# Two-layer block with two attention branches, spatial gating and merged output

A Trainium2 kernel in raw Bass, and a series of changes to it. Each change is traced through the code, then its result is given.

The kernel runs `DEPTH` layers over five 128-token tiles, with projections, two attention branches, a spatial gating branch, gates and an output projection. In the projections and gates each fp32 operand is split into a high and a low part, and such a product is three tensor-engine matmuls. The units in `SPLIT_UNITS` pass through a three-slot `raw` ring into the four-slot `w_hi` and `w_lo` rings. The tensor, scalar and vector engines walk the same list `ORDER`, and `bank_plan` assigns PSUM banks to stages in advance, with `FORMER` naming the stages whose drain must come first. Semaphore counts such as `filled`, `drained`, `w_ready` and `merged` order the engines within a layer.

## The inputs

The reference program's inputs, by name, type and shape:

~~~text
x_prompt: float32 [1, 128, 1024]
x_sample: float32 [1, 512, 1024]
cache_a_k: float32 [1, 2, 128, 2, 64]
cache_a_v: float32 [1, 2, 128, 2, 64]
cache_b_k: float32 [1, 2, 128, 2, 64]
cache_b_v: float32 [1, 2, 128, 2, 64]
c: float32 [1, 1024]
c_ctx: float32 [1024]
w_mod: float32 [2, 1024, 3072]
b_mod: float32 [2, 3072]
w_in: float32 [2, 1024, 4096]
q_norm: float32 [2, 64]
k_norm: float32 [2, 64]
sink: float32 [2, 8]
sgu_g: float32 [2, 512]
sgu_b: float32 [2, 512]
w_spatial: float32 [2, 4, 128, 128]
b_spatial: float32 [2, 4, 128]
w_proj_a: float32 [2, 512, 1024]
w_proj_b: float32 [2, 512, 1024]
w_proj_c: float32 [2, 512, 1024]
w_gate: float32 [2, 1024, 3072]
b_gate: float32 [2, 3072]
w_out: float32 [2, 1024, 1024]
ln_g: float32 [2, 1024]
ln_b: float32 [2, 1024]
~~~

## The kernel

This version passes the check below. Parts that the changes do not touch are left out, as marked.

~~~python
from contextlib import ExitStack
import numpy as np
import concourse.bass as bass
from concourse import mybir
P = 128
F32 = mybir.dt.float32
F32R = mybir.dt.float32r
ALU = mybir.AluOpType
ACT = mybir.ActivationFunctionType
AX = mybir.AxisListType
D = 1024
DEPTH = 2
T = 5
TOK = T * P
HALF = TOK // 2
HD = 64
NKV = 2
GRP = 4
KT_D = D // P
BW = 512
KT_B = BW // P
COLS = 256
UK = 4
RAW = 3
RING = 4
EPS = 1e-6
ALPHA = (2 * DEPTH) ** 0.25
NEG = -1e30
CACHE = T
UNIT = 1024
BANKS = 8
IN_GROUPS = {"q_a": (0, 512), "kv_a": (512, 256), "g_a": (768, 512),
             "q_b": (1280, 512), "kv_b": (1792, 256), "g_b": (2048, 512),
             "u_c": (2560, 512), "v_c": (3072, 512), "g_c": (3584, 512)}
QUERY_TILES = (1, 2, 3, 4, 0)
HEADS = NKV * GRP
def key_slots(branch, tile):
    if tile == 0:
        return [(0, None)]
    if branch == "a":
        return [(s, None) for s in (1, 2, 3, 4, CACHE)]
    band = [(s, {-1: "before", 0: None, 1: "after"}[s - tile]) for s in (tile - 1, tile, tile + 1) if 1 <= s < T]
    return band + [(CACHE, None)]
def layer_order():
    order, units, split_units, uses, last_use = [], [], [], {}, {}
    waiting, turned = [], []
    def use(kind, index, rows, col, width):
        mine = []
        nk = UNIT // width
        for k0 in range(0, rows, nk):
            units.append((kind, index, k0, nk, col, width))
            mine.append(len(split_units))
            split_units.append(len(units) - 1)
        return mine
    def evacuate(n):
        for _ in range(min(n, len(waiting))):
            name, t = waiting.pop(0)
            order.append(("in", name, t))
            turned.append((name, t))
    def turn(n):
        for _ in range(min(n, len(turned))):
            name, t = turned.pop(0)
            br = name[-1]
            if name.startswith("kv"):
                order.append(("kt", br, t))
                if t == T - 1:
                    order.append(("kt", br, CACHE))
            if name.startswith("q"):
                order.extend([("qt", br, kv, t) for kv in range(NKV)])
    def dense(name, heavy):
        col, width = IN_GROUPS[name]
        mine = use("in", 0, KT_D, col, width)
        uses[name] = mine
        for n, u in enumerate(mine):
            evacuate(3 if n == 0 else 1)
            order.append(("mm", name, n))
            last_use[u] = ("mm", name, n) if u != mine[-1] else ("in", name, 1)
            turn((2, 1, 2, 0)[n])
        waiting.extend((name, t) for t in range(T))
        if not heavy:
            turn(T)
            evacuate(T)
            turned.clear()
    def flush():
        while waiting or turned:
            evacuate(1)
            turn(1)
    def attention(br):
        n = HEADS * T
        order.extend([("s", br, 0), ("s", br, 1)])
        for i in range(n + 3):
            if i < n:
                order.append(("pt", br, i))
            if i + 2 < n:
                order.append(("s", br, i + 2))
            if 1 <= i <= n:
                order.append(("pv", br, i - 1))
            if i >= GRP + 1 and (i - 2) % GRP == GRP - 1:
                order.append(("ot", br, (i - 2) // GRP))
    def gates(r):
        for g in range(D // COLS):
            gate = use("gate", 0, KT_D, r * D + g * COLS, COLS)
            proj = use("proj", r, KT_B, g * COLS, COLS)
            for j in (2 * g, 2 * g + 1):
                uses[("z", r, j)] = gate
                uses[("y", r, j)] = proj
            if (r, g) == (2, D // COLS - 1):
                order.extend([("z", r, 2 * g), ("bc", 7 + g), ("z", r, 2 * g + 1)])
                order.extend([("m", j) for j in range(2 * g)])
                order.extend([("y", r, 2 * g), ("y", r, 2 * g + 1)])
            else:
                order.append(("z", r, 2 * g))
                if r == 2 and g:
                    order.append(("bc", 7 + g))
                order.extend([("y", r, 2 * g), ("z", r, 2 * g + 1), ("y", r, 2 * g + 1)])
            for u in gate:
                last_use[u] = ("z", r, 2 * g + 1)
            for u in proj:
                last_use[u] = ("y", r, 2 * g + 1)
            if r == 2:
                order.append(("mod", 8 + g))
    for b in range(8):
        units.extend([("mod", 0, 0, UK, b * COLS, COLS), ("mod", 0, UK, UK, b * COLS, COLS)])
        order.append(("mod", b))
    order.append(("cols",))
    order.extend([("h", j) for j in range(KT_D)])
    for r, br in enumerate("ab"):
        dense("kv_" + br, True)
        dense("q_" + br, True)
        dense("g_" + br, False)
        flush()
        attention(br)
        gates(r)
    for name in ("v_c", "g_c", "u_c"):
        dense(name, False)
    flush()
    for g in range(KT_B):
        order.append(("mix", g))
        if g:
            order.append(("ct", g - 1))
    order.append(("ct", KT_B - 1))
    gates(2)
    order.extend([("m", j) for j in range(KT_D - 2, KT_D)] + [("bc", 11)])
    uses["out0"] = use("out", 0, KT_D, 0, 512)
    uses["out1"] = use("out", 0, KT_D, 512, 512)
    for n, u in enumerate(uses["out0"]):
        order.append(("mm", "out0", n))
        last_use[u] = ("mm", "out0", n) if u != uses["out0"][-1] else ("out", 0, 1)
    order.extend([("out", 0, t) for t in range(T)] + [("out", 1, t) for t in range(T)])
    after = {}
    for n in range(RING, len(split_units)):
        after.setdefault(last_use[n - RING], []).append(n)
    for n, e in enumerate([("cols",), ("cols",), ("h", 3), ("h", 5), ("h", 7)][:RING]):
        after.setdefault(e, []).append(n)
    full = []
    for e in order:
        full.append(e)
        full.extend(("split", n) for n in after.get(e, []))
    return full, units, split_units, uses, last_use
ORDER, UNITS, SPLIT_UNITS, USES, LAST_USE = layer_order()
def bank_plan():
    place, former, count, holder = {}, {}, [0] * BANKS, [None] * BANKS
    taken, busy, clock = [-1] * BANKS, {}, 0
    def take(stage, banks, first=None, hold=False):
        nonlocal clock
        clock += 1
        if first is None:
            options = [b for b in range(0, BANKS, banks) if not any(b + i in busy.values() for i in range(banks))]
            first = min(options, key=lambda b: max(taken[b:b + banks]))
        if hold:
            busy[stage] = first
        place[stage] = (first, count[first])
        count[first] += 1
        former[stage] = sorted({holder[b] for b in range(first, first + banks)} - {None}, key=str)
        for b in range(first, first + banks):
            holder[b] = stage
            taken[b] = clock
    for e in ORDER:
        kind = e[0]
        if e in busy:
            clock += 1
            taken[busy.pop(e)] = clock
        if kind in ("mod", "bc", "kt", "qt"):
            take(e, 1)
        elif kind in ("cols", "h", "z", "y", "mix", "ct"):
            take(e, 2)
        elif kind == "mm" and e[2] == 0:
            for t in range(T):
                take(("out", 0, t) if e[1] == "out0" else ("in", e[1], t), 1, hold=True)
        elif kind == "out" and e[1] == 1:
            take(e, 1)
        elif kind == "s":
            take(e, 2, 2 * (e[2] % 2))
        elif kind == "ot":
            holder[6 + e[2] % 2] = e
    return place, former
PLACE, FORMER = bank_plan()
def build(nc, a, outs):
    with ExitStack() as ctx:
        def sb(name, shape, dt=F32):
            return ctx.enter_context(nc.sbuf_tensor(name, shape, dt))
        def sem(name):
            return ctx.enter_context(nc.semaphore(name))
        x = sb("x", [P, T, D])
        h_hi, h_lo = sb("h_hi", [P, KT_D, TOK], F32R), sb("h_lo", [P, KT_D, TOK], F32R)
        o_hi, o_lo = sb("o_hi", [P, KT_B, TOK], F32R), sb("o_lo", [P, KT_B, TOK], F32R)
        w_hi, w_lo = sb("w_hi", [P, RING, UNIT], F32R), sb("w_lo", [P, RING, UNIT], F32R)
# ... lines 208 to 211 left out
        pick = sb("pick", [P, 2, P])
        silu_c = sb("silu_c", [P, KT_D, 32])
        c_in = sb("c_in", [P, 2, KT_D])
        rope = sb("rope", [P, T - 1, 2, HD])
        norm = sb("norm", [P, 2, 2, HD])
        table = sb("table", [P, 2, T - 1, 2, HD])
        sink = sb("sink", [P, 2 * GRP])
        b_mod_col = sb("b_mod_col", [P, 2 * KT_D])
        b_gate_col = sb("b_gate_col", [P, 3 * KT_D])
        b_sp_col = sb("b_sp_col", [P, KT_B])
        w_sp_t = sb("w_sp_t", [P, KT_B, P])
        cache_k = sb("cache_k", [P, 2, NKV, 2, HD])
        k_st = sb("k_st", [P, 3, NKV, 2, HD])
        cache_v = sb("cache_v", [P, 2, P])
        ada = sb("ada", [P, 2 * KT_D, 2])
        bn = sb("bn", [P, T, 2, 6])
        mv = sb("mv", [P, T, 2])
# ... lines 229 to 240 left out
        MERGE = 20480
        ARENA = 59904
        sb("phase_memory", [P, (MERGE + ARENA + 64) // 4])
        def at(name, offset, shape, dt=F32):
            size = int(np.prod(shape[1:])) * 4
            assert offset + size <= MERGE + ARENA, name
            return nc.alloc_sbuf_tensor_at(name, shape, dt, offset=at0 + offset)
# ... lines 248 to 278 left out
        ps = ctx.enter_context(nc.psum_tensor("ps", [P, BANKS, 512], F32))
        def slot(b, banks=2):
            return ps[:, b:b + banks, :].rearrange("p b n -> p (b n)")
# ... lines 282 to 285 left out
        late = sem("late")
        ends = sem("ends")
        raw_full = [sem(f"raw_full{i}") for i in range(RAW)]
        mod_half = sem("mod_half")
        modg_in = sem("modg_in")
        hi_made = sem("hi_made")
        w_ready = sem("w_ready")
        filled = [sem(f"filled{i}") for i in range(BANKS)]
        drained = [sem(f"drained{i}") for i in range(BANKS)]
        w_used = sem("w_used")
        var_ready, rstd_ready = sem("var_ready"), sem("rstd_ready")
        xn_ready, hh_ready, h_ready = sem("xn_ready"), sem("hh_ready"), sem("h_ready")
        wsp_ready = sem("wsp_ready")
        sq_ready, staged = sem("sq_ready"), sem("staged")
        t_hi = sem("t_hi")
        nm_ready = sem("nm_ready")
        sink_exp = sem("sink_exp")
        p_turned = sem("p_turned")
        pt_a, pt_b = sem("pt_a"), sem("pt_b")
        o_full, o_used = sem("o_full"), sem("o_used")
        og_ready, ot_full, ot_done = sem("og_ready"), sem("ot_full"), sem("ot_done")
        vn_ready = sem("vn_ready")
        merged = sem("merged")
        m_hi, m_ready = sem("m_hi"), sem("m_ready")
        nmr_ready, x_normed, x_scaled, x_done = (sem(n) for n in ("nmr_ready", "x_normed", "x_scaled", "x_done"))
        state_out = sem("state_out")
        pe_step, act_step, dve_step, pool_step = (sem(n) for n in ("pe_step", "act_step", "dve_step", "pool_step"))
        final = sem("final")
        per_layer = [w_used, params, late, ends, *raw_full, mod_half, modg_in, hi_made, w_ready, *filled, *drained, var_ready,
                     rstd_ready, xn_ready, hh_ready, h_ready, wsp_ready, sq_ready, staged, t_hi, nm_ready,
                     sink_exp, p_turned, pt_a, pt_b, o_full, o_used, og_ready, ot_full, ot_done, vn_ready,
                     merged, m_hi, m_ready, nmr_ready, x_normed, x_scaled,
                     x_done, state_out, pe_step, act_step, dve_step, pool_step]
        class Tally:
            def __init__(self, eng, step):
                self.eng, self.step, self.n = eng, step, {}
            def did(self, instruction, semaphore=None):
                s = semaphore or self.step
                instruction.then_inc(s, 1)
                self.n[s.name] = self.n.get(s.name, 0) + 1
                return s, self.n[s.name]
            def count(self, semaphore):
                return self.n.get(semaphore.name, 0)
        def wait_filled(eng, stage):
            s, k = PLACE[stage]
            eng.wait_ge(filled[s], k + 1)
            return s
        def wait_drained(eng, stage):
            s, k = PLACE[stage]
            eng.wait_ge(drained[s], k + 1)
        def raw_at(n):
            return n % RAW, 16 * (n // RAW + 1)
        with nc.Block() as block:
            @block.sync
            def _(sp):
                sp.dma_start(x[:, 0, :], a["x_prompt"][0]).then_inc(loaded, 16)
                for t in range(1, T):
                    sp.dma_start(x[:, t, :], a["x_sample"][0, (t - 1) * P:t * P, :]).then_inc(loaded, 16)
            @block.scalar
            def _(act):
                act.dma_start(c_in[:, 0, :], a["c_ctx"].rearrange("(j p) -> p j", p=P), allow_slow_non_contiguous=True).then_inc(setup, 16)
                act.dma_start(c_in[:, 1, :], a["c"][0].rearrange("(j p) -> p j", p=P), allow_slow_non_contiguous=True).then_inc(setup, 16)
                act.dma_start(rope[:, :, :, :], a["rope"]).then_inc(loaded, 16)
                act.wait_ge(setup, 32)
                act.wait_ge(consts, 1)
                act.activation(silu_c[:, :, 0:2], c_in[:, :, :].rearrange("p s j -> p j s"), ACT.Silu).then_inc(act_step, 1)
                act.wait_ge(act_step, 1)
            @block.gpsimd
            def _(pool):
                mine = [0]
                def step(ins):
                    mine[0] += 1
                    ins.then_inc(consts, 1)
                    pool.wait_ge(consts, mine[0])
                step(pool.memset(silu_c[:, :, :], 0.0))
                step(pool.memset(minus_half[:, :], -0.5))
# ... lines 362 to 375 left out
            def _(dve):
                dve.wait_ge(consts, 16)
                dve.tensor_copy(ident_r[:, :], ident[:, :]).then_inc(dve_step, 1)
                dve.tensor_copy(mask_r[:, :, :].rearrange("p s n -> p (s n)"), hf[:, 0, 0:2 * P]).then_inc(dve_step, 1)
                dve.wait_ge(dve_step, 2)
        with nc.Fori(0, DEPTH) as layer:
# ... lines 382 to 386 left out
            N_UNITS_MAIN = len(UNITS)
            def of_layer(name):
                src = a[name]
                return src[(bass.ds(layer, 1),) + (slice(None),) * (len(src.shape) - 1)]
            def unit_source(kind, index, k0, nk, col, width):
                w = w_of[(kind, index) if kind == "proj" else kind]
                rows = w[bass.ds(layer, 1), k0 * P:(k0 + nk) * P, col:col + width]
                return rows.rearrange("a (k p) n -> p (a k) n", p=P)
            with nc.Block() as block:
                def normalise(act, tally, t):
                    act.wait_ge(nmr_ready, t + 1)
                    tally.did(act.activation(x[:, t, :], x[:, t, :], ACT.Identity, bias=nmr[:, t:t + 1],
                                             scale=rstd[:, t:t + 1]), x_normed)
                def apply_ln_g(dve, did, t):
                    dve.wait_ge(x_normed, t + 1)
                    did(dve.tensor_tensor(x[:, t, :], x[:, t, :], ln_g_bc[:, :], ALU.mult), x_scaled)
                def add_ln_b(pool, did, t):
                    pool.wait_ge(x_scaled, t + 1)
                    did(pool.tensor_tensor(x[:, t, :], x[:, t, :], ln_b_bc[:, :], ALU.add), x_done)
                    if t == T - 1:
                        pool.wait_ge(x_done, T)
                @block.sync
                def _(sp):
# ... lines 410 to 423 left out
                def _(pe):
                    tally = Tally(pe, pe_step)
                    def begin(stage):
                        for f in FORMER[stage]:
                            if f[0] == "ot":
                                pe.wait_ge(ot_done, TILE_NO[f[1:]] + 1)
                            else:
                                wait_drained(pe, f)
                        return PLACE[stage][0]
                    def split_product(out, st_hi, st_lo, mv_hi, mv_lo, start, stop):
                        pe.matmul(out, st_hi, mv_hi, start=start, stop=False)
                        pe.matmul(out, st_hi, mv_lo, start=False, stop=False)
                        return pe.matmul(out, st_lo, mv_hi, start=False, stop=stop)
                    def ring(u, k):
                        width = UNITS[SPLIT_UNITS[u]][5]
                        cols = slice(k * width, (k + 1) * width)
                        return w_hi[:, u % RING, cols], w_lo[:, u % RING, cols]
                    def tile_product(stage, u, k_first, ready):
                        _, _, _, nk, _, width = UNITS[SPLIT_UNITS[u]]
                        t, b = stage[2], PLACE[stage][0]
                        for k in range(nk):
                            kk = k_first + k
                            if ready is not None:
                                pe.wait_ge(ready, kk + 1)
                            wh, wl = ring(u, k)
                            tok = slice(t * P, (t + 1) * P)
                            last = split_product(ps[:, b, 0:width], h_hi[:, kk, tok], h_lo[:, kk, tok], wh, wl,
                                                 kk == 0, kk == KT_D - 1)
                        return last
# ... lines 453 to 468 left out
                    def channel_rows(stage, act_hi, act_lo, kt):
# ... lines 470 to 473 left out
                        for k in range(kt):
                            if j % 2 == 0 and k % UK == 0:
                                pe.wait_ge(w_ready, mine[k // UK] + 1)
                            wh, wl = ring(mine[k // UK], k % UK)
                            for part, (w, acts) in enumerate(((wh, act_hi), (wh, act_lo), (wl, act_hi))):
# ... lines 479 to 483 left out
                    for e in ORDER:
# ... lines 485 to 579 left out
                        elif kind == "pt":
# ... lines 581 to 584 left out
                            if na:
                                pe.wait_ge(pt_a, na)
                            if nb:
                                pe.wait_ge(pt_b, nb)
                            first = pt_split(len(keys))
                            for n in range(len(keys)):
# ... lines 591 to 594 left out
                        elif kind == "pv":
# ... lines 596 to 598 left out
                            na, nb = PT_COUNT[(br, i)]
                            pe.wait_ge(pt_a, na + 1)
                            if len(keys) > pt_split(len(keys)):
                                pe.wait_ge(pt_b, nb + 1)
                            o = TILE_NO[(br, i // GRP)]
                            if hh == 0 and o >= 2:
                                pe.wait_ge(ot_done, o - 1)
                            for n, (ks, _) in enumerate(keys):
                                v = cache_v[:, "ab".index(br), kv * HD:(kv + 1) * HD] if ks == CACHE \
# ... lines 608 to 611 left out
                        elif kind == "ot":
                            o = TILE_NO[e[1:]]
                            pe.wait_ge(og_ready, o + 1)
                            for c in range(2):
                                last = pe.transpose(ps[:, 6 + o % 2, c * P:(c + 1) * P],
# ... lines 617 to 620 left out
                        elif kind == "y":
                            if e[2] == 0:
                                if e[1] < 2:
                                    pe.wait_ge(ot_done, TILE_NO[("ab"[e[1]], NKV * T - 1)] + 1)
                                else:
                                    for g in range(KT_B):
                                        wait_drained(pe, ("ct", g))
                            channel_rows(e, o_hi, o_lo, KT_B)
                        elif kind == "mix":
                            g = e[1]
                            s = begin(e)
                            pe.wait_ge(vn_ready, T)
                            pe.matmul(slot(s)[:, 0:4 * P], w_sp_t[:, g, :], vn[:, 0:4, g * P:(g + 1) * P],
                                      start=True, stop=True)
# ... lines 635 to 637 left out
                        elif kind == "ct":
# ... lines 639 to 644 left out
                            tally.did(last, filled[s])
                        elif kind == "out" and e[1] == 1:
                            begin(e)
                            for n, u in enumerate(USES["out1"]):
                                if e[2] == 0:
                                    pe.wait_ge(w_ready, u + 1)
                                last = tile_product(e, u, n * UNITS[SPLIT_UNITS[u]][3], None)
                            tally.did(last, filled[PLACE[e][0]])
                @block.scalar
                def _(act):
                    tally = Tally(act, act_step)
                    def load(sm, dst, src, by_element=False):
                        act.dma_start(dst, src, allow_slow_non_contiguous=by_element).then_inc(sm, 16)
# ... lines 658 to 660 left out
                        row = of_layer(name)
                        load(params, norm[:, n, 0, :], row.to_broadcast([P, HD]))
                        load(params, norm[:, n, 1, 0:HD // 2], row[:, HD // 2:HD].to_broadcast([P, HD // 2]))
                        load(params, norm[:, n, 1, HD // 2:HD], row[:, 0:HD // 2].to_broadcast([P, HD // 2]))
                    load(params, sink[:, :], of_layer("sink").to_broadcast([P, 2 * GRP]))
                    for n, br in enumerate("ab"):
                        keys = a[f"cache_{br}_k"][0, bass.ds(layer, 1)].rearrange("a p h d -> p (a h) d")
                        vs = a[f"cache_{br}_v"][0, bass.ds(layer, 1)].rearrange("a p h d -> p (a h d)")
                        for dup in range(2):
                            load(params, cache_k[:, n, :, dup, :], keys)
                        load(params, cache_v[:, n, :], vs)
                    load(params, b_gate_col[:, :], of_layer("b_gate").rearrange("a (j p) -> p (a j)", p=P), True)
                    load(params, b_sp_col[:, :], of_layer("b_spatial").rearrange("a g p -> p (a g)"), True)
                    def split_hi(n):
                        m = SPLIT_UNITS[n]
                        r, full = raw_at(m)
                        act.wait_ge(raw_full[r], full)
                        if n >= RING:
                            last = LAST_USE[n - RING]
                            if last in W_USED_NO:
                                act.wait_ge(w_used, W_USED_NO[last])
                            elif last[0] in ("in", "out") and last[1] != 1:
                                wait_filled(act, last[:2] + (T - 1,))
                            else:
                                wait_filled(act, last)
                        tally.did(act.activation(w_hi[:, n % RING, :], raw[:, r, :], ACT.Copy), hi_made)
                    pt_b_done = 0
                    for e in ORDER:
                        kind = e[0]
                        if kind == "split":
                            split_hi(e[1])
                        elif kind == "mod" and e[1] >= 8:
                            g = e[1] - 8
                            if g < 3:
                                wait_filled(act, e)
                                for half in range(2):
                                    load(modg_in, mod_raw[:, half, :, :],
                                         unit_source("mod", 0, half * UK, UK, (9 + g) * COLS, COLS))
                        elif kind == "h":
                            wait_drained(act, e)
                            tally.did(act.activation(h_hi[:, e[1], :], hf[:, e[1] % 2, :], ACT.Copy), hh_ready)
                        elif kind == "in":
                            _, name, t = e
                            if name in ("kv_a", "q_a"):
# ... lines 705 to 739 left out
                        elif kind == "s":
# ... lines 741 to 745 left out
                            if i >= 2:
                                act.wait_ge(p_turned, u - 1)
                            c = u % 8
                            tally.did(act.activation(prob[:, i % 2, 0:n], slot(s)[:, 0:n], ACT.Exp,
                                                     bias=neg_top[:, c:c + 1], accum_out=psums[:, c:c + 1]), drained[s])
                            if br == "b":
                                head = i % HEADS
                                tally.did(act.activation(psink[:, c:c + 1], sink[:, head:head + 1], ACT.Exp,
                                                         bias=neg_top[:, c:c + 1]), sink_exp)
                        elif kind == "pt":
                            _, br, i = e
                            nk = len(key_slots(br, QUERY_TILES[i // HEADS]))
                            first = pt_split(nk)
                            if nk > first:
                                u = UNIT_NO[(br, i)]
                                act.wait_ge(p_turned, u + 1)
                                if i >= 2:
                                    act.wait_ge(o_full, u - 1)
                                tally.did(act.activation(prob_t[:, i % 2, first:nk, :].rearrange("p k n -> p (k n)"),
                                                         ps[:, 5, 0:(nk - first) * P], ACT.Copy), pt_b)
                        elif kind == "ot":
                            _, br, j = e
                            o = TILE_NO[(br, j)]
                            t, kv = QUERY_TILES[j // NKV], j % NKV
                            act.wait_ge(ot_full, o + 1)
                            tally.did(act.activation(o_hi[:, 2 * kv:2 * kv + 2, t * P:(t + 1) * P],
                                                     ps[:, 6 + o % 2, 0:2 * P].rearrange("p (c n) -> p c n", c=2), ACT.Copy),
                                      t_hi)
                        elif kind == "z":
                            _, r, j = e
                            s = wait_filled(act, e)
                            n = r * KT_D + j
                            if n >= 2:
                                wait_drained(act, ("y", (n - 2) // KT_D, (n - 2) % KT_D))
                            tally.did(act.activation(sg[:, j % 2, :].rearrange("p (b n) -> p b n", b=2),
                                                     ps[:, s:s + 2, 0:HALF], ACT.Sigmoid,
                                                     bias=b_gate_col[:, n:n + 1]), drained[s])
                            if r == 2 and j == 0:
                                for half in range(2):
                                    load(modg_in, mod_raw[:, half, :, :], unit_source("mod", 0, half * UK, UK, 8 * COLS, COLS))
                                load(ends, b_modg_bc[:, :], of_layer("b_mod")[:, 2 * D:3 * D].to_broadcast([P, D]))
                                load(ends, ln_g_bc[:, :], of_layer("ln_g").to_broadcast([P, D]))
                                load(ends, ln_b_bc[:, :], of_layer("ln_b").to_broadcast([P, D]))
                        elif kind == "ct":
                            g = e[1]
                            s = wait_filled(act, e)
                            tally.did(act.activation(o_hi[:, g, :], slot(s)[:, 0:TOK], ACT.Copy), t_hi)
                        elif kind == "m":
                            j = e[1]
                            act.wait_ge(merged, KT_D + j + 1)
                            if j == 0:
                                wait_filled(act, ("z", 2, KT_D - 1))
                            tally.did(act.activation(h_hi[:, j, :], merge[:, j, :], ACT.Copy), m_hi)
                        elif kind == "out" and e[1] == 1:
                            if e[2] >= 1:
                                normalise(act, tally, e[2] - 1)
                    normalise(act, tally, T - 1)
                    act.wait_ge(state_out, 64)
                @block.vector
                def _(dve):
                    tally = Tally(dve, dve_step)
                    did = tally.did
                    rstds = [0]
                    outs_seen = [0]
                    def after(token):
                        dve.wait_ge(*token)
                    def ask_rstd(instruction):
                        return did(instruction, var_ready)
                    def await_rstd():
                        rstds[0] += 1
                        dve.wait_ge(rstd_ready, rstds[0])
                    def moments(t, halves):
                        for n, src in enumerate(halves):
                            tok = did(dve.bn_stats(bn[:, t, n, :], src))
                        after(tok)
                        return dve.bn_aggr(mv[:, t, :], bn[:, t, 0:len(halves), :])
                    def drain(instruction, stage):
                        did(instruction, drained[PLACE[stage][0]])
                        wait_drained(dve, stage)
                    def rotate(dst, src, tab, heads, dup, stage):
# ... lines 826 to 831 left out
                        last = dve.tensor_tensor(rs[:, :, half:HD], src[:, :, 0:half],
                                                 tab[:, 1:2, half:HD].to_broadcast([P, heads, half]), ALU.mult)
                        if stage is None:
                            after(did(last))
                        else:
# ... lines 837 to 907 left out
                    for e in ORDER:
# ... lines 909 to 996 left out
                        elif kind == "pt":
                            _, br, i = e
                            first = pt_split(len(key_slots(br, QUERY_TILES[i // HEADS])))
                            u = UNIT_NO[(br, i)]
                            dve.wait_ge(p_turned, u + 1)
                            if i >= 2:
                                dve.wait_ge(o_full, u - 1)
                            did(dve.tensor_copy(prob_t[:, i % 2, 0:first, :].rearrange("p k n -> p (k n)"),
                                                ps[:, 4, 0:first * P]), pt_a)
                        elif kind == "pv" and e[2] % GRP == GRP - 1:
# ... lines 1007 to 1014 left out
                            if br == "b":
                                dve.wait_ge(sink_exp, u + 1 - SINK_FIRST)
                                after(did(dve.tensor_tensor(den, den, psink[:, c0:c0 + GRP], ALU.add)))
                            after(did(dve.reciprocal(ro, den)))
                            if o >= 2:
                                dve.wait_ge(ot_full, o - 1)
                            dve.wait_ge(o_full, u + 1)
                            dst = og[:, o % 2, :].rearrange("p (h d) -> p h d", h=GRP)
                            after(did(dve.tensor_tensor(dst, ps[:, 6 + o % 2, 0:COLS].rearrange("p (h d) -> p h d", h=GRP),
# ... lines 1024 to 1035 left out
                        elif kind == "y":
# ... lines 1037 to 1044 left out
                            else:
                                n = (r - 1) * KT_D + j
                                if n >= 2:
                                    dve.wait_ge(merged, n - 1)
                                did(dve.tensor_tensor(gy[:, j % 2, :].rearrange("p (b n) -> p b n", b=2), y, g2, ALU.mult),
                                    drained[s])
# ... lines 1051 to 1065 left out
                        elif kind == "m":
                            j = e[1]
                            dve.wait_ge(m_hi, j + 1)
                            did(dve.tensor_tensor(h_lo[:, j, :], merge[:, j, :], h_hi[:, j, :], ALU.subtract), m_ready)
                        elif kind == "out":
# ... lines 1071 to 1090 left out
                def _(pool):
# ... lines 1092 to 1094 left out
                    def root(out, src, eps):
                        asked[0] += 1
                        pool.wait_ge(var_ready, asked[0])
                        n = out.shape[-1]
                        pool.wait_ge(*did(pool.tensor_scalar(with_eps[:, 0:n], src, eps, None, ALU.add)))
                        did(pool.tensor_tensor(out, with_eps[:, 0:n], minus_half[:, 0:n], ALU.pow), rstd_ready)
                    root(rstd[:, :], rstd[:, :], EPS)
# ... lines 1102 to 1127 left out
            def _(sp):
                sp.dma_start(outs["y_prompt"][0], x[:, 0, :]).then_inc(final, 16)
                for t in range(1, T):
                    sp.dma_start(outs["y_sample"][0, (t - 1) * P:t * P, :], x[:, t, :]).then_inc(final, 16)
                sp.wait_ge(final, 16 * T)
def k_buffer(t):
    return 0 if t == 0 else 1 + (t - 1) % 2
def pt_split(n):
    return {1: 1, 3: 2, 4: 2, 5: 3}[n]
def key_runs(keys):
    runs = []
    for n, (s, _) in enumerate(keys):
        if runs and runs[-1][2] + runs[-1][1] == s * P and runs[-1][1] < 512:
            runs[-1][1] += P
        else:
            runs.append([n * P, P, s * P])
    return runs
# ... lines 1145 to 1174 left out
STAGED, SQ_NO, SQ_STAGED, T_HI_NO, UNIT_NO, TILE_NO, PT_COUNT, W_USED_NO, FORMER_OF_ATTENTION = numbers()
SINK_FIRST = UNIT_NO[("b", 0)]
PARAM_LOADS = 1 + 6 + 1 + 6 + 2
_INS = ['x_prompt', 'x_sample', 'cache_a_k', 'cache_a_v', 'cache_b_k', 'cache_b_v', 'c', 'c_ctx', 'w_mod', 'b_mod',
        'w_in', 'q_norm', 'k_norm', 'sink', 'sgu_g', 'sgu_b', 'w_spatial', 'b_spatial', 'w_proj_a', 'w_proj_b',
        'w_proj_c', 'w_gate', 'b_gate', 'w_out', 'ln_g', 'ln_b']
_OUTS = {"y_prompt": (1, P, D), "y_sample": (1, 4 * P, D), "state_a_k": (1, DEPTH, P, NKV, HD),
         "state_a_v": (1, DEPTH, P, NKV, HD), "state_b_k": (1, DEPTH, P, NKV, HD), "state_b_v": (1, DEPTH, P, NKV, HD)}
def rope_constants():
    grid_w, freqs, n = 64, HD // 4, 4 * P
    row = np.repeat(np.arange(n // grid_w, dtype=np.float32), grid_w)
    col = np.tile(np.arange(grid_w, dtype=np.float32), n // grid_w)
    inv = np.power(np.float32(10000.0), -np.arange(freqs, dtype=np.float32) / np.float32(freqs))
    ang = np.concatenate([row[:, None] * inv, col[:, None] * inv], axis=-1)
    c, s = np.cos(ang), np.sin(ang)
    both = np.stack([np.concatenate([c, c], -1), np.concatenate([-s, s], -1)], axis=1)
    return np.ascontiguousarray(both.reshape(4, P, 2, HD).transpose(1, 0, 2, 3)).astype(np.float32)
def kernel(**inputs):
# ... lines 1193 to 1197 left out
    for name in _INS:
        v = np.ascontiguousarray(inputs[name])
        arrays[f"in_{name}"] = v
        args[name] = nc.dram_tensor(f"in_{name}", v.shape, mybir.dt.from_np(v.dtype), kind="ExternalInput").ap()
    arrays["rope_table"] = rope_constants()
    args["rope"] = nc.dram_tensor("rope_table", (P, T - 1, 2, HD), F32, kind="ExternalInput").ap()
    for name, shape in _OUTS.items():
        outs[name] = nc.dram_tensor(name, shape, F32, kind="ExternalOutput").ap()
# ... lines 1206 to 1209 left out
~~~

## The check

Each version is built for the chip and then run in the instruction-level simulator with its race detector on. The run must end, and the outputs must be finite and agree with the reference within bounds. A version can fail by a data race (a PSUM bank conflict among them), a semaphore race, a deadlock, NaN or inf, wrong values, a read of memory that it has not written, or a refusal by the build. The simulator fills memory that was never written with NaN and refuses most reads of bytes that still belong to an earlier tile.

## Change 1, to the kernel above

This one passes the check and is taken as given; some later changes start from it.

~~~diff
--- before.py
+++ after.py
@@ -304,17 +304,19 @@
         pt_a, pt_b = sem("pt_a"), sem("pt_b")
         o_full, o_used = sem("o_full"), sem("o_used")
         og_ready, ot_full, ot_done = sem("og_ready"), sem("ot_full"), sem("ot_done")
-        vn_ready = sem("vn_ready")
-        merged = sem("merged")
+        vn_in, vn_ready = sem("vn_in"), sem("vn_ready")
+        mixed = sem("mixed")
+        rows_ready = sem("rows_ready")
+        gy_ready, merged = sem("gy_ready"), sem("merged")
         m_hi, m_ready = sem("m_hi"), sem("m_ready")
-        nmr_ready, x_normed, x_scaled, x_done = (sem(n) for n in ("nmr_ready", "x_normed", "x_scaled", "x_done"))
+        y_done, nmr_ready, x_normed, x_scaled, x_done = (sem(n) for n in ("y_done", "nmr_ready", "x_normed", "x_scaled", "x_done"))
         state_out = sem("state_out")
         pe_step, act_step, dve_step, pool_step = (sem(n) for n in ("pe_step", "act_step", "dve_step", "pool_step"))
         final = sem("final")
         per_layer = [w_used, params, late, ends, *raw_full, mod_half, modg_in, hi_made, w_ready, *filled, *drained, var_ready,
                      rstd_ready, xn_ready, hh_ready, h_ready, wsp_ready, sq_ready, staged, t_hi, nm_ready,
-                     sink_exp, p_turned, pt_a, pt_b, o_full, o_used, og_ready, ot_full, ot_done, vn_ready,
-                     merged, m_hi, m_ready, nmr_ready, x_normed, x_scaled,
+                     sink_exp, p_turned, pt_a, pt_b, o_full, o_used, og_ready, ot_full, ot_done, vn_in, vn_ready,
+                     mixed, rows_ready, gy_ready, merged, m_hi, m_ready, y_done, nmr_ready, x_normed, x_scaled,
                      x_done, state_out, pe_step, act_step, dve_step, pool_step]
         class Tally:
             def __init__(self, eng, step):
~~~

## Change 2, on top of change 1

~~~diff
--- before.py
+++ after.py
@@ -75,7 +75,7 @@
             evacuate(3 if n == 0 else 1)
             order.append(("mm", name, n))
             last_use[u] = ("mm", name, n) if u != mine[-1] else ("in", name, 1)
-            turn((2, 1, 2, 0)[n])
+            turn(2 if n == 0 else 1)
         waiting.extend((name, t) for t in range(T))
         if not heavy:
             turn(T)
@@ -315,8 +315,8 @@
         final = sem("final")
         per_layer = [w_used, params, late, ends, *raw_full, mod_half, modg_in, hi_made, w_ready, *filled, *drained, var_ready,
                      rstd_ready, xn_ready, hh_ready, h_ready, wsp_ready, sq_ready, staged, t_hi, nm_ready,
-                     sink_exp, p_turned, pt_a, pt_b, o_full, o_used, og_ready, ot_full, ot_done, vn_in, vn_ready,
-                     mixed, rows_ready, gy_ready, merged, m_hi, m_ready, y_done, nmr_ready, x_normed, x_scaled,
+                     sink_exp, p_turned, pt_a, pt_b, o_full, o_used, og_ready, ot_full, ot_done, vn_ready,
+                     merged, m_hi, m_ready, nmr_ready, x_normed, x_scaled,
                      x_done, state_out, pe_step, act_step, dve_step, pool_step]
         class Tally:
             def __init__(self, eng, step):
@@ -794,7 +794,7 @@
                             tally.did(act.activation(o_hi[:, g, :], slot(s)[:, 0:TOK], ACT.Copy), t_hi)
                         elif kind == "m":
                             j = e[1]
-                            act.wait_ge(merged, KT_D + j + 1)
+                            act.wait_ge(merged, 2 * KT_D + j + 1 - KT_D)
                             if j == 0:
                                 wait_filled(act, ("z", 2, KT_D - 1))
                             tally.did(act.activation(h_hi[:, j, :], merge[:, j, :], ACT.Copy), m_hi)
~~~

The change makes `dense` turn two, one, one and one tiles over its four units, takes the five recently added semaphores out of `per_layer`, and rewrites the `merged` wait value. Two things are to be checked: whether each `kt` still precedes the `in` that reuses its `k_st` buffer, and whether none of the five semaphores taken out of `per_layer` is incremented or awaited inside the layer loop.

`evacuate(3)` ahead of the first `q_a` product emits `in` for `kv_a` tiles 0, 1 and 2, and `turn` then takes 2, 1, 1 and 1. The entries run in 0, 1, 2; kt 0, 1; in 3; kt 2; in 4; kt 3; and, behind the fourth `mm`, kt 4 and `CACHE`. `k_buffer` gives tiles 0 to 4 the buffers 0, 1, 2, 1, 2. Tile 3 reuses buffer 1 behind kt 1, and tile 4 reuses buffer 2 behind kt 2. Against `(2, 1, 2, 0)` only the last tile's turn moves, behind the fourth `mm`, so the `in`, `kt` and `qt` entries keep their order. When kt 4 and `CACHE` take a bank, all five `kv_a` banks are released and `q_a` holds five of eight, so three are free.

The version it starts from gained `vn_in`, `mixed`, `rows_ready`, `gy_ready` and `y_done` only as `sem` calls and entries of `per_layer`. Taking the entries out leaves five allocated counts that nothing raises or awaits, and the other 59 stay listed. The `merged` wait is 2 * 8 + j + 1 - 8 = j + 9, which equals `KT_D + j + 1`.

Verdict: it passes the check.

Result: the version passed the check.

## Change 3, on top of change 1

~~~diff
--- before.py
+++ after.py
@@ -75,7 +75,7 @@
             evacuate(3 if n == 0 else 1)
             order.append(("mm", name, n))
             last_use[u] = ("mm", name, n) if u != mine[-1] else ("in", name, 1)
-            turn((2, 1, 2, 0)[n])
+            turn(2 if n == 1 else 1)
         waiting.extend((name, t) for t in range(T))
         if not heavy:
             turn(T)
@@ -177,9 +177,7 @@
             taken[b] = clock
     for e in ORDER:
         kind = e[0]
-        if e in busy:
-            clock += 1
-            taken[busy.pop(e)] = clock
+        busy.pop(e, None)
         if kind in ("mod", "bc", "kt", "qt"):
             take(e, 1)
         elif kind in ("cols", "h", "z", "y", "mix", "ct"):
@@ -794,7 +792,7 @@
                             tally.did(act.activation(o_hi[:, g, :], slot(s)[:, 0:TOK], ACT.Copy), t_hi)
                         elif kind == "m":
                             j = e[1]
-                            act.wait_ge(merged, KT_D + j + 1)
+                            act.wait_ge(merged, 2 * KT_D + j + 1 - KT_D)
                             if j == 0:
                                 wait_filled(act, ("z", 2, KT_D - 1))
                             tally.did(act.activation(h_hi[:, j, :], merge[:, j, :], ACT.Copy), m_hi)
~~~

The change makes `dense` turn one, two, one and one tiles, stops `bank_plan` from refreshing `taken` when a held bank is released, and rewrites the `merged` wait value. Two things are to be checked: whether `FORMER` makes the tensor engine await the drain of every bank it retakes, and whether each `kt` precedes the `in` that reuses its `k_st` buffer.

`busy.pop(e, None)` frees a bank at its `in` entry, while `holder` still records that stage. `FORMER` of the next stage there names it, and `begin` awaits its drain, so the first place holds. `taken`, however, now keeps the clock of the take. The `kv_a` tiles 0 to 4 take banks 2 to 6 at clocks 18 to 22. With tiles 0 to 2 released, `q_a` takes banks 7, 0, 1, 2, 3, and kt 0 gets bank 4 at clock 28.

The turns are now 1, 2, 1, 1, so the entries run kt 0, in 3, `mm` 1, kt 1. At kt 1 banks 4 (28) and 5 (21) are free, and it takes bank 5 as the third stage counted there, after `mod` 5 and `kv_a` tile 3. Its `begin` awaits `drained[5]` at 2, the drain of tile 3.

`k_buffer(3)` and `k_buffer(1)` are both 1, so the evacuation of tile 3 must hold until kt 1 has read `k_st`, when `filled[5]` reaches 3. The tensor engine awaits tile 3's drain, and tile 3 awaits a transpose not yet begun. Neither count can move: deadlock.

Verdict: it deadlocks.

Result: the version deadlocked.

~~~text
DeadlockException: Deadlock detected!
simulate(): machine quiescent with 19 timeline(s) still parked — deadlock:
  core 0 I-1089: parked on SemWait { wait: SyncWait { sync_type: semaphore, id: 126, ant_name: Some("drained5"), wait_mode: sem_ge_imm, wait_value: Some(2), wait_reg: None }, receive_overhead_ns: 12 }
  core 0 I-422: parked on SemWait { wait: SyncWait { sync_type: semaphore, id: 112, ant_name: Some("w_ready"), wait_mode: sem_ge_imm, wait_value: Some(8), wait_reg: None }, receive_overhead_ns: 0 }
  core 0 I-5941: parked on SemWait { wait: SyncWait { sync_type: semaphore, id: 118, ant_name: Some("filled5"), wait_mode: sem_ge_imm, wait_value: Some(3), wait_reg: None }, receive_overhead_ns: 8 }
[cut]
~~~

## Change 4, on top of change 1

~~~diff
--- before.py
+++ after.py
@@ -53,13 +53,13 @@
             split_units.append(len(units) - 1)
         return mine
     def evacuate(n):
+        ready = turned[:]
+        del turned[:]
         for _ in range(min(n, len(waiting))):
             name, t = waiting.pop(0)
             order.append(("in", name, t))
             turned.append((name, t))
-    def turn(n):
-        for _ in range(min(n, len(turned))):
-            name, t = turned.pop(0)
+        for name, t in ready:
             br = name[-1]
             if name.startswith("kv"):
                 order.append(("kt", br, t))
@@ -72,19 +72,15 @@
         mine = use("in", 0, KT_D, col, width)
         uses[name] = mine
         for n, u in enumerate(mine):
-            evacuate(3 if n == 0 else 1)
             order.append(("mm", name, n))
-            last_use[u] = ("mm", name, n) if u != mine[-1] else ("in", name, 1)
-            turn((2, 1, 2, 0)[n])
-        waiting.extend((name, t) for t in range(T))
-        if not heavy:
-            turn(T)
-            evacuate(T)
-            turned.clear()
+            last_use[u] = ("mm", name, n)
+            if n == len(mine) - 1:
+                evacuate(T)
+                waiting.extend((name, t) for t in range(T))
+            evacuate(1 if n < len(mine) - 1 else 2 if heavy else T)
     def flush():
         while waiting or turned:
-            evacuate(1)
-            turn(1)
+            evacuate(T)
     def attention(br):
         n = HEADS * T
         order.extend([("s", br, 0), ("s", br, 1)])
@@ -145,7 +141,7 @@
     uses["out1"] = use("out", 0, KT_D, 512, 512)
     for n, u in enumerate(uses["out0"]):
         order.append(("mm", "out0", n))
-        last_use[u] = ("mm", "out0", n) if u != uses["out0"][-1] else ("out", 0, 1)
+        last_use[u] = ("mm", "out0", n)
     order.extend([("out", 0, t) for t in range(T)] + [("out", 1, t) for t in range(T)])
     after = {}
     for n in range(RING, len(split_units)):
@@ -177,9 +173,7 @@
             taken[b] = clock
     for e in ORDER:
         kind = e[0]
-        if e in busy:
-            clock += 1
-            taken[busy.pop(e)] = clock
+        busy.pop(e, None)
         if kind in ("mod", "bc", "kt", "qt"):
             take(e, 1)
         elif kind in ("cols", "h", "z", "y", "mix", "ct"):
@@ -681,8 +675,8 @@
                             last = LAST_USE[n - RING]
                             if last in W_USED_NO:
                                 act.wait_ge(w_used, W_USED_NO[last])
-                            elif last[0] in ("in", "out") and last[1] != 1:
-                                wait_filled(act, last[:2] + (T - 1,))
+                            elif last[0] == "mm":
+                                wait_filled(act, ("out", 0, T - 1) if last[1] == "out0" else ("in", last[1], T - 1))
                             else:
                                 wait_filled(act, last)
                         tally.did(act.activation(w_hi[:, n % RING, :], raw[:, r, :], ACT.Copy), hi_made)
~~~

The change folds `turn` into `evacuate`, reorders evacuations around the `mm` entries, records the last unit's use as its `mm`, and drops the `taken` refresh. Two things are to be checked: whether `take` always finds enough banks outside `busy`, and whether `split_hi` overwrites a `w_hi` slot only after all `T` tiles of the unit's last `mm` have read it.

An `mm` with index 0 takes five of eight banks. A heavy group ends with `evacuate(2)`, leaving three held, so the next group takes exactly the five free ones. A light group ends with `evacuate(T)` and holds none. In a group after a heavy one, each `evacuate(1)` appends its `in`, freeing one bank, before it turns `ready`. At kt 0 bank 4, just freed by `kv_a` tile 2, is the one free bank, so kt 0 takes it and awaits that tile's drain. The entries run in 0, 1, 2; kt 0, 1; in 3; kt 2; in 4, so tiles 3 and 4 reuse `k_st` buffers 1 and 2 behind kt 1 and kt 2. The `in`, `kt` and `qt` entries keep the order of the version before, so no evacuation awaits a later transpose.

`last_use` names `("mm", name, n)` in unit order, so the splits ascend. An `mm` in `W_USED_NO` keeps its `w_used` wait. The new branch awaits the fill of tile 4, `T - 1`, which follows that tile's stopping product in the last unit. Matmuls complete in program order (the Trainium skill, "TensorE: Matmul & The Clock Gate"), so tiles 0 to 3 have read the slot too. The `mm` precedes the split in `ORDER`, so the wait closes no circle.

Verdict: it passes the check.

Result: the version passed the check.

## Change 5, on top of change 4

~~~diff
--- before.py
+++ after.py
@@ -141,7 +141,7 @@
     uses["out1"] = use("out", 0, KT_D, 512, 512)
     for n, u in enumerate(uses["out0"]):
         order.append(("mm", "out0", n))
-        last_use[u] = ("mm", "out0", n)
+        last_use[u] = ("mm", "out0", n) if n < 3 else ("out", 0, T - 1)
     order.extend([("out", 0, t) for t in range(T)] + [("out", 1, t) for t in range(T)])
     after = {}
     for n in range(RING, len(split_units)):
@@ -788,7 +788,7 @@
                             tally.did(act.activation(o_hi[:, g, :], slot(s)[:, 0:TOK], ACT.Copy), t_hi)
                         elif kind == "m":
                             j = e[1]
-                            act.wait_ge(merged, KT_D + j + 1)
+                            act.wait_ge(merged, 2 * KT_D + j + 1 - KT_D)
                             if j == 0:
                                 wait_filled(act, ("z", 2, KT_D - 1))
                             tally.did(act.activation(h_hi[:, j, :], merge[:, j, :], ACT.Copy), m_hi)
~~~

The change records the last use of the fourth `out0` unit as `("out", 0, T - 1)` instead of its `mm`, and rewrites the `merged` wait value. Two things are to be checked: whether the split moved behind that entry still precedes the `("out", 1, 0)` products that await its `w_ready`, and whether the `split_hi` branch now taken covers every read of the reused `w_hi` slot.

`order.extend([("out", 0, t) for t in range(T)] + [("out", 1, t) for t in range(T)])` places `("out", 0, 4)` directly before `("out", 1, 0)`. `full.extend` puts a split right behind its entry, so the fourth `out1` split lands between the two. The other three follow `mm` 0, 1 and 2 of `out0`, so the numbers ascend. `pe.wait_ge(w_ready, u + 1)` belongs to `("out", 1, 0)`, which is later. The scalar engine's `out` branch acts only when `e[1] == 1`, so it reaches the split without awaiting any `out1` product.

At width 512 a unit holds two k-tiles, so the fourth `out0` unit carries `kk` 6 and 7, and with `RING` at 4 the fourth `out1` unit reuses its slot. `last[0]` is `"out"`, so the `mm` branch is passed over and `wait_filled(act, last)` awaits tile 4. That fill follows the stopping product at `kk` 7. The Trainium skill ("TensorE: Matmul & The Clock Gate") has matmuls complete in program order, so the reads of tiles 0 to 3 are over as well. The `merged` wait is still j + 9.

Verdict: it passes the check.

Result: the version passed the check.
